# A change to a kernel

A Trainium2 kernel in raw Bass. Each change is traced through the code before it is run; then its result is given, and at the end why.

## The inputs

From the reference program:

~~~python
D_MODEL = 1024
BATCH = 1
SEQ = 256
DEPTH = 1
DEC_BATCH = 8
DEC_SEQ = 1
PAST_LEN = 256
PAGE_SIZE = 128
N_HEADS = 16
N_KV_HEADS = 8
HEAD_DIM = 64
ATT_WIDTH = N_HEADS * HEAD_DIM
KV_WIDTH = N_KV_HEADS * HEAD_DIM
Q_BLOCK = 128
FORGET_BIAS_INIT = 3.0
SSM_EXPAND = 2
D_INNER = SSM_EXPAND * D_MODEL
SSM_HEAD_DIM = 64
SSM_HEADS = D_INNER // SSM_HEAD_DIM
SSM_GROUPS = 4
D_STATE = 128
CONV_WIDTH = 4
CONV_DIM = D_INNER + 2 * SSM_GROUPS * D_STATE
SSD_CHUNK = 128
N_EXPERTS = 16
N_EXPERT_GROUPS = 4
EXPERTS_PER_GROUP = N_EXPERTS // N_EXPERT_GROUPS
TOP_K = 2
D_FF_EXPERT = D_MODEL // 2
IN_SIZES = (ATT_WIDTH, KV_WIDTH, KV_WIDTH, N_HEADS, D_INNER, CONV_DIM, SSM_HEADS, D_MODEL, D_MODEL)
IN_DIM = ATT_WIDTH + 2 * KV_WIDTH + N_HEADS + D_INNER + CONV_DIM + SSM_HEADS + 2 * D_MODEL
EPS = 1e-6
kernel_name = 'fox_ssd_gated_moe_adaln_decode_step'
~~~

The reference program's inputs, by name, type and shape:

~~~text
x_prompt: float32 [1, 256, 1024]
x_sample: float32 [8, 1, 1024]
cache_k: float32 [1, 20, 128, 8, 64]
cache_v: float32 [1, 20, 128, 8, 64]
cache_logf: float32 [1, 20, 128, 16]
state_ssm: float32 [1, 8, 32, 64, 128]
state_conv: float32 [1, 8, 3, 3072]
page_table: int32 [8, 2]
c_prompt: float32 [1, 1024]
c_sample: float32 [8, 1024]
w_mod: float32 [1, 1024, 6144]
b_mod: float32 [1, 6144]
g_norm1: float32 [1, 1024]
g_norm2: float32 [1, 1024]
w_in: float32 [1, 1024, 9264]
b_f: float32 [1, 16]
g_q: float32 [1, 64]
g_k: float32 [1, 64]
conv_w: float32 [1, 4, 3072]
conv_b: float32 [1, 3072]
dt_bias: float32 [1, 32]
a_log: float32 [1, 32]
d_skip: float32 [1, 32]
g_ssm: float32 [1, 2048]
w_pa: float32 [1, 1024, 1024]
w_pb: float32 [1, 2048, 1024]
w_o: float32 [1, 1024, 1024]
w_router: float32 [1024, 16]
b_router: float32 [16]
w_gate: float32 [1, 16, 1024, 512]
w_up: float32 [1, 16, 1024, 512]
w_down: float32 [1, 16, 512, 1024]
~~~

## The kernel

This version passes the check below. Parts that the changes do not touch are left out, as marked.

~~~python
import concourse.bass as bass
from concourse import mybir
from contextlib import ExitStack
F32 = mybir.dt.float32
BF16 = mybir.dt.bfloat16
I32 = mybir.dt.int32
ALU = mybir.AluOpType
ACT = mybir.ActivationFunctionType
AX = mybir.AxisListType
D = 1024
NP, NS = 256, 8
T = NP + NS
NC = NS + 1
KD = D // 128
NH, NKV, HD = 16, 8, 64
PAGE, NPG = 128, 2
KVW = NKV * HD
DI, SH, SG, NST = 2048, 32, 4, 128
CD = DI + 2 * SG * NST
NCB = CD // 128
NXB = DI // 128
HB = SH + NH
NE, EPG, NG, FF = 16, 4, 4, 512
EPS = 1e-6
COL_K, COL_V, COL_F = D, D + KVW, D + 2 * KVW
COL_Z = COL_F + NH
COL_X = COL_Z + DI
COL_DT = COL_X + CD
COL_G = COL_DT + SH
IN_DIM = COL_G + 2 * D
TOK = [(0, 128), (128, 128), (256, NS)]
SW = 256
SLOT = KD * SW
NSLOT = 6
NBANK = 7
BLK = 64
XW = 3 + NP + 4 * NS
XO = XW - 3
def build(nc, t):
    ctx = ExitStack()
    with ctx:
        def sb(name, shape, dt=F32):
            return ctx.enter_context(nc.sbuf_tensor(name, shape, dt))
        def sem(name):
            return ctx.enter_context(nc.semaphore(name))
# ... lines 46 to 63 left out
        thr = sb("round_limits", [1, 4])
        epsc = sb("eps_col", [128, 1])
        vec = sb("vectors", [128, 200])
        gqk = sb("qk_gain", [128, 2])
# ... lines 68 to 86 left out
        exo = sb("expanded", [128, NXB, 2 * NS + 1])
        sm2 = sb("small", [128, 64])
        fdw = sb("head_work", [HB, 3, T])
        mrow = sb("mod_rows", [128, SW])
        stT = sb("conv_states", [128, NCB, 24])
        zsS = sb("z_samples", [128, NXB, NS])
        ARENA = 14464
        ar = sb("arena", [128, ARENA])
        at = [0]
        def part(n):
            o = at[0]
            at[0] += n
            assert at[0] <= ARENA, at[0]
            return ar[:, o:o + n]
        qkT = part(12 * T).rearrange("p (c t) -> p c t", c=12)
        vtok = part(3 * KVW).rearrange("p (a f) -> p a f", a=3)
# ... lines 103 to 105 left out
        pbT = part(4 * 384)
        pb = pbT[:, 0:768].rearrange("p (s k) -> p s k", s=2)
        pT = pbT[:, 768:1536].rearrange("p (s k) -> p s k", s=2)
        vT = pbT[:, 0:4 * T].rearrange("p (c t) -> p c t", c=4)
# ... lines 110 to 140 left out
        gT = ar[:, 0:16 * T].rearrange("p (c t) -> p c t", c=16)
        mslot = [ar[:, 4224 + i * 4096:4224 + (i + 1) * 4096] for i in range(2)] + [yq[:, 0:4096]] + \
                [ring[:, i * 4096:(i + 1) * 4096] for i in range(3)]
        def blocks(a, n):
            return u[:].rearrange("p c t -> p (c t)")[:, a:a + n]
        h2tok = blocks(0, 3 * D).rearrange("p (a d) -> p a d", a=3)
        xg = blocks(3 * D, 2 * D).rearrange("p (k s) -> p k s", k=KD)
# ... lines 148 to 151 left out
        gact = ar[:, 2592:3104]
        aT = ar[:, 3104:3616].rearrange("p (k s) -> p k s", k=4)
        mr = ar[:, 4224 + 2 * 4096:ARENA]
        lgT = mr[:, 0:T]
        def rows3(o, n=NE):
            return mr[:, o:o + 3 * n].rearrange("p (a e) -> p a e", a=3)
        lg, cmb, asg, rank, prg = (rows3(264 + 48 * i) for i in range(5))
        rt = [rows3(504 + 12 * i, 4) for i in range(12)]
# ... lines 160 to 163 left out
        Y = attT
        yout = yq[:, 0:3 * D].rearrange("p (a d) -> p a d", a=3)
        banks = [ctx.enter_context(nc.psum_tensor(f"bank{i}", [128, 512], F32)) for i in range(8)]
        sbank = banks[7]
        jobs = [("cT",), ("vecs",)] + [("xt", a, f) for a in range(3) for f in range(2)]
        jobs += [("ssq", 0), ("mod", 0), ("modt", 0), ("cst", 0), ("cst", 1), ("mod", 1), ("modt", 1), ("fd",)]
# ... lines 170 to 201 left out
        for i, j in enumerate(merge):
            if i % 3 == 2 and i // 3 < NS:
                jobs += [("ssm", i // 3)]
            jobs += [j]
        jobs += [("yn",)]
        jobs += [("pb", i) for i in range(8)] + [("o", i) for i in range(8)]
        jobs += [("ssq", 1), ("lr",), ("lt",)] + [("ht", a, f) for a in range(3) for f in range(2)] + [("rk",)]
        late = [("yt", a, f) for f in range(2) for a in range(3)]
        NOBANK = {"ss", "ssm", "sc"}
# ... lines 211 to 221 left out
        def slots_of(j):
            k = j[0]
            if k == "mod":
                return [("mod", 4 * j[1] + i) for i in range(4)]
            if k in ("q", "k", "v", "xbc", "z", "g"):
                base = {"q": 0, "k": COL_K, "v": COL_V, "xbc": COL_X, "z": COL_Z, "g": COL_G}[k]
                return [("in", base + SW * (j[1] // 2))]
            if k in ("pa", "o"):
                return [(k, j[1] // 2)]
            if k == "pb":
                return [(k, j[1] // 2, 0), (k, j[1] // 2, 1)]
            return []
        loads, last_user = [], {}
        for j in jobs:
            for s in slots_of(j):
                if s not in last_user:
                    loads.append(s)
                last_user[s] = j
        narrow = range(jobs.index(("z", 0)), jobs.index(("y", 1, 7)) + 1)
        slot_at, slot_count, arrived_at, held_by, before = {}, [0] * NSLOT, {}, {}, {}
        z_over = {}
        order = list(range(NSLOT))
        for s in loads:
# ... lines 245 to 247 left out
            if user in narrow:
                order = [i for i in order if i < 4] + [4, 5]
            slot_count[r] += 16 * (4 if s[0] == "pa" else 4 if s[0] == "in" and s[1] < D else 1)
            slot_at[s], arrived_at[s] = r, slot_count[r]
            before[s] = held_by.get(r)
            if r >= 4 and user < narrow[0]:
                z_over[r] = s
            held_by[r] = s
        slot_full = [sem(f"slot_full{i}") for i in range(NSLOT)]
        def slot(s):
            r = slot_at[s]
            return ring[:, r * SLOT:(r + 1) * SLOT].rearrange("p (k n) -> p k n", k=KD)
        small_in = sem("conditions_and_vectors_landed")
        x_in = sem("x_landed")
# ... lines 262 to 335 left out
        kv_full = [sem(f"cache_page_landed{i}") for i in range(4)]
        st_full = [sem(f"state_landed{i}") for i in range(2)]
        st_out = [sem(f"state_stored{i}") for i in range(2)]
        o_fs = sem("ssm_prompt_stored")
        moe_full = [sem(f"expert_matrix_landed{i}") for i in range(6)]
        def stepper(eng, own):
            n = {}
            def link(ins, s=own):
                n[s.name] = n.get(s.name, 0) + 1
                ins.then_inc(s, 1)
                eng.wait_ge(s, n[s.name])
            return link
        def filled(eng, j):
            b, n = bank_of[j]
            eng.wait_ge(bank_filled[b], n)
            return banks[b]
        def release(eng, ins, j):
            b, n = bank_of[j]
            ins.then_inc(bank_read[b], 1)
            eng.wait_ge(bank_read[b], n)
        def read_out(eng, j):
            b, n = bank_of[j]
            eng.wait_ge(bank_read[b], n)
        wmod = t["w_mod"].rearrange("o (k p) n -> p (o k) n", p=128)
        win = t["w_in"].rearrange("o (k p) n -> p (o k) n", p=128)
        wpa = t["w_pa"].rearrange("o (m h s d) n -> (o h) s d m n", h=2, s=2, d=HD)
        wpb = t["w_pb"].rearrange("o (k p) n -> p (o k) n", p=128)
        wo = t["w_o"].rearrange("o (k p) n -> p (o k) n", p=128)
        wg = t["w_gate"].rearrange("o e (k p) n -> (o e) p k n", p=128)
        wu = t["w_up"].rearrange("o e (k p) n -> (o e) p k n", p=128)
        wdn = t["w_down"].rearrange("o e (k p) n -> (o e) p k n", p=128)
        ck = t["cache_k"].rearrange("o g k h d -> (o g) k (h d)")
        cv = t["cache_v"].rearrange("o g k h d -> (o g) k (h d)")
        clf = t["cache_logf"].rearrange("o g k h -> (o g) k h")
        st_d = t["state_ssm"].rearrange("o b (c h) p n -> (o b) (h p) c n", h=2)
        so_d = t["ssm_sample"].rearrange("o b (c h) p n -> (o b) (h p) c n", h=2)
        fs_d = t["ssm_prompt"].rearrange("o b (c h) p n -> (o b) (h p) c n", h=2)
        bc_d = t["bc_scratch"]
        block = ctx.enter_context(nc.Block())
        @block.sync
        def _(sp):
            xp = t["x_prompt"].rearrange("o q d -> (o q) d")
            sp.dma_start(xin[:, 0, :], xp[0:128, :]).then_inc(x_in, 16)
            sp.dma_start(xin[:, 1, :], xp[128:256, :]).then_inc(x_in, 16)
            sp.dma_start(xin[0:NS, 2, :], t["x_sample"].rearrange("b o d -> (b o) d")).then_inc(x_in, 16)
            sp.dma_start(wfd[:, :, 0:SH], win[:, :, COL_DT:COL_DT + SH]).then_inc(late_in, 16)
            sp.dma_start(wfd[:, :, SH:HB], win[:, :, COL_F:COL_F + NH]).then_inc(late_in, 16)
            sp.dma_start(wr[:], t["w_router"].rearrange("(k p) e -> p k e", p=128)).then_inc(late_in, 16)
            for h in range(2):
                sp.dma_start(gqk[64 * h:64 * h + 64, 0:1], t["g_q"].rearrange("o d -> d o")).then_inc(late_in, 16)
                sp.dma_start(gqk[64 * h:64 * h + 64, 1:2], t["g_k"].rearrange("o d -> d o")).then_inc(late_in, 16)
            sp.dma_start(hcol[0:SH, 0:1], t["dt_bias"].rearrange("o d -> d o")).then_inc(late_in, 16)
            sp.dma_start(hcol[SH:HB, 0:1], t["b_f"].rearrange("o d -> d o")).then_inc(late_in, 16)
            sp.dma_start(hcol[0:SH, 1:2], t["a_log"].rearrange("o d -> d o")).then_inc(late_in, 16)
            sp.dma_start(hcol[0:SH, 2:3], t["d_skip"].rearrange("o d -> d o")).then_inc(late_in, 16)
            sp.dma_start(brow[:], t["b_router"].rearrange("(d o) -> d o", o=1)).then_inc(late_in, 16)
            sp.wait_ge(small_in, 16 * 8)
            stored = 0
            def store_states(j):
                nonlocal stored
                while stored < NS and jobs.index(("ssm", stored)) < jobs.index(j):
                    sp.wait_ge(st_new, 2 * stored + 2)
                    sp.dma_start(so_d[stored], sst[stored % 2].rearrange("p (c n) -> p c n", c=NXB))\
                      .then_inc(st_out[stored % 2], 16)
                    stored += 1
            for s in loads:
                if before[s]:
                    store_states(last_user[before[s]])
                    b, use = bank_of[last_user[before[s]]]
                    sp.wait_ge(bank_filled[b], use)
                    if z_over.get(slot_at[s]) == before[s]:
                        sp.wait_ge(zg_done, NXB // 2)
                r, dst, c0 = slot_at[s], slot(s), SW * s[1]
                if s[0] == "mod":
                    sp.dma_start(dst, wmod[:, :, c0:c0 + SW]).then_inc(slot_full[r], 16)
                elif s[0] == "in" and s[1] < D:
                    for q in range(2):
                        for h in range(2):
                            o, c = HD * (2 * q + h), s[1] + HD * (2 * h + q)
                            sp.dma_start(dst[:, :, o:o + HD], win[:, :, c:c + HD]).then_inc(slot_full[r], 16)
                elif s[0] == "in":
                    sp.dma_start(dst, win[:, :, s[1]:s[1] + SW]).then_inc(slot_full[r], 16)
                elif s[0] == "o":
                    sp.dma_start(dst, wo[:, :, c0:c0 + SW]).then_inc(slot_full[r], 16)
                elif s[0] == "pb":
                    sp.dma_start(dst, wpb[:, KD * s[2]:KD * s[2] + KD, c0:c0 + SW]).then_inc(slot_full[r], 16)
                else:
                    dv = dst.rearrange("p (m s) n -> p s m n", s=2)
                    for h in range(2):
                        for q in range(2):
                            sp.dma_start(dv[64 * h:64 * h + 64, q], wpa[h, q, :, :, c0:c0 + SW])\
                              .then_inc(slot_full[r], 16)
            def experts(it, j):
                for i, w in enumerate((wg, wu, wdn)):
                    if it is not None:
                        sp.wait_ge((gate_done, up_done, down_done)[i], it * 2 + 1 if i == 2 else it + 1)
                    else:
                        if i == 0:
                            for q in range(2):
                                sp.wait_ge(st_out[q], 16 * (NS // 2))
                            sp.wait_ge(y_sq, 1)
                        bk, use = bank_of[("pb" if i == 1 else "o", 7)]
                        if i:
                            sp.wait_ge(bank_filled[bk], use)
                    for e in range(2):
                        s = 2 * i + e
                        if it is None and s == 3:
                            bk, use = bank_of[("o", 7)]
                            sp.wait_ge(bank_filled[bk], use)
                        sp.dma_start(mslot[s].rearrange("p (k n) -> p k n", k=KD if i < 2 else FF // 128),
                                     w[2 * j + e]).then_inc(moe_full[s], 16)
            store_states(("o", 7))
            experts(None, 0)
            with sp.Fori(1, NE // 2) as j:
                experts(j, j)
            sp.wait_ge(rk_ready, 1)
            rounds = sp.value_load(rounds_sb[0:1, 0:1], min_val=1, max_val=5)
            with sp.If(rounds > 1):
                with sp.Fori(1, rounds) as r:
                    with sp.Fori(0, NE // 2) as j:
                        experts(r * 8 + j, j)
            for j in late:
                a, f, (t0, n) = j[1], j[2], TOK[j[1]]
                read_out(sp, j)
                dst = t["y_prompt"].rearrange("o q d -> (o q) d")[t0:t0 + n] if a < 2 else \
                    t["y_sample"].rearrange("b o d -> (b o) d")
                sp.dma_start(dst[:, 512 * f:512 * f + 512], yout[0:n, a, 512 * f:512 * f + 512]).then_inc(o_y, 16)
            sp.wait_ge(o_y, 16 * 6)
            sp.wait_ge(o_fs, 64)
            sp.wait_ge(o_small, 16 * 5)
            sp.wait_ge(o_k, 48)
            sp.wait_ge(o_tail, 16 * 12)
        @block.gpsimd
        def _(pool):
            link = stepper(pool, pool_step)
            g = nc.gpsimd
            link(g.memset(ident[:], 0.0))
            link(g.affine_select(out=ident[:], in_=ident[:], compare_op=ALU.not_equal, fill=1.0, base=0,
                                 pattern=[[-1, 128]], channel_multiplier=1), consts)
            link(g.memset(cT[:], 0.0), consts)
            link(g.memset(onesf[:], 1.0))
            link(g.memset(epsc[:], EPS))
            link(g.memset(blk[:], 0.0))
            link(g.memset(blk[0:64, 0:64], 1.0))
            link(g.memset(blk[64:128, 64:128], 1.0), consts)
            link(g.memset(qbd[:], 0.0), qbd_zero)
            link(g.memset(ntri[:], -1.0))
            link(g.affine_select(out=ntri[:], in_=ntri[:], compare_op=ALU.is_ge, fill=0.0, base=-128,
# ... lines 484 to 511 left out
            def page(i):
                return pool.value_load(pgs[0:1, bass.ds(i, 1)], min_val=0, max_val=ck.shape[0] - 1)
            with pool.Fori(0, NS) as b:
                for q in range(NPG):
# ... lines 516 to 518 left out
            for kind, cache in enumerate((ck, cv)):
                for b in range(NS):
                    if kind == 1 or b >= 4:
                        bk, use = bank_of[("sk", b - 4, 1) if kind == 0 else ("sk", b + 4, 1) if b < 4 else ("so", 0)]
                        pool.wait_ge(bank_filled[bk], use)
                    with pool.Fori(0, NPG) as q:
# ... lines 525 to 543 left out
            def load_state(b):
                if b >= 2:
                    pool.wait_ge(st_prod, b - 1)
                pool.dma_start(bc[b % 2], bc_d[b:b + 1, :].to_broadcast([128, 2 * SG * NST]))\
                    .then_inc(bc_full[b % 2], 16)
                if b >= 2:
                    pool.wait_ge(st_out[b % 2], 16 * (b // 2))
                pool.dma_start(sst[b % 2].rearrange("p (c n) -> p c n", c=NXB), st_d[b]).then_inc(st_full[b % 2], 16)
            for b, j in enumerate((("y", 1, 7), ("fs", 3))):
                bk, use = bank_of[j]
# ... lines 554 to 571 left out
        def _(act):
# ... lines 573 to 577 left out
            o = 0
            for name, n in (("b_mod", 48), ("g_norm1", 8), ("g_norm2", 8), ("g_ssm", 16), ("conv_b", 24)):
                act.dma_start(vrow[o:o + n, 0, :], t[name].rearrange("o (k p) -> (o k) p", p=128)).then_inc(small_in, 16)
                o += n
            act.dma_start(vrow[0:96, 1, :], t["conv_w"].rearrange("o w (k p) -> (o w k) p", p=128)).then_inc(small_in, 16)
            act.dma_start(csin[0:24, :], t["state_conv"].rearrange("o b w c -> (o b w) c")).then_inc(st_in, 16)
            act.dma_start(pgs[:], t["page_table"].rearrange("(o b) g -> o (b g)", o=1)).then_inc(pt_in, 16)
            act.wait_ge(small_in, 16 * 8)
            link(fn(crow[0:NC, :], crow[0:NC, :], ACT.Silu), cond_ready)
            def shifted(i):
                for c in range(KD):
                    act.wait_ge(hs_ready, KD * i + c + 1)
                    fn(hT[:, c, 0:NP], u[:, c, 0:NP], ACT.Identity, bias=modT[:, 24 * i + c, NS:NC]).then_inc(h_ready, 1)
            def conv_silu(i):
                act.wait_ge(conv_ready, i + 1)
                link(fn(u[:, i, 0:NP], cacc[:, i % 2, 0:NP], ACT.Silu))
                link(fn(u[:, i, NP:T], cacc[:, i % 2, NP + 3:XO:4], ACT.Silu), u_ready)
            for j in jobs:
                k = j[0]
                if k == "sp":
                    conv_silu(NCB - 1)
                    act.wait_ge(ss_max, 1)
                    link(fn(ps_s, sbank[:, 0:257], ACT.Exp, bias=sm2[:, 8:9], accum_out=sm2[:, 9:10]), ss_exp)
                if k == "lt":
                    act.wait_ge(asg_ready, 1)
                    link(fn(lg, lg, ACT.Exp), rk_exp)
                ps = filled(act, j) if k in ("mod", "ssq", "q", "k", "qn", "kn", "v", "kt", "vt", "pt", "o2", "xbc",
                                             "sk", "sp", "so", "ct", "bs", "bt", "s1", "fs", "z", "g", "yp", "yn",
                                             "ht") else None
                if k == "mod":
                    release(act, fn(mrow[:], ps[:, 0:SW], ACT.Copy), j)
                elif k == "ssq":
                    act.wait_ge(consts, 3)
                    release(act, fn(rs[:, 0, :], ps[:, 0:T], ACT.Sqrt, bias=epsc[:], scale=1.0 / D), j)
                    if j[1] == 1:
                        shifted(1)
                elif k == "fd":
                    shifted(0)
                    read_out(act, j)
                    link(fn(fdw[:, 0, :], fd[:], ACT.Abs))
                    link(fn(hcol[0:SH, 1:2], hcol[0:SH, 1:2], ACT.Exp))
                    link(fn(fdw[:, 0, :], fdw[:, 0, :], ACT.Exp, scale=-1.0), fd_exp)
                    act.wait_ge(fd_sp, 1)
                    for c in range(2):
                        cols = slice(128 * c, 128 * c + 128)
                        link(fn(fdw[0:SH, 1, cols], acsT[0:SH, cols], ACT.Exp,
                                bias=acsT[0:SH, 128 * c + 127:128 * c + 128], scale=-1.0))
                    link(fn(fdw[0:SH, 2, 0:128], fdw[0:SH, 2, 0:128], ACT.Exp))
                    link(fn(ex[:, NS:2 * NS], ex[:, NS:2 * NS], ACT.Exp), fd_e)
                elif k == "ft":
                    read_out(act, j)
                    act.dma_start(t["logf_prompt"].rearrange("o b (a p) h -> p (o b a) h", p=128),
                                  lft[:, 0:2, :]).then_inc(o_small, 16)
                    act.dma_start(t["logf_sample"].rearrange("o b q h -> (o b q) h"), lft[0:NS, 2, :])\
                       .then_inc(o_small, 16)
                elif k in ("q", "k"):
                    release(act, fn(qkT[:, j[1] + (8 if k == "k" else 0), :], ps[:, 0:T], ACT.Copy), j)
                elif k in ("qn", "kn"):
                    if k == "qn":
                        act.wait_ge(qk_ready, 1 + j[1] // 4)
                    release(act, fn(rs[:, j[1] % 4, :], ps[:, 0:T], ACT.Sqrt, bias=epsc[:], scale=1.0 / HD), j)
                elif k == "v":
                    release(act, fn(vT[:, j[1], :], ps[:, 0:T], ACT.Copy), j)
                elif k in ("kt", "vt"):
                    a, (t0, n) = j[1], TOK[j[1]]
                    o, kind = (ktok[0:n, :], "k") if k == "kt" else (vtok[0:n, a, :], "v")
                    if k == "kt" and a:
                        act.wait_ge(o_k, 16 * a)
                    release(act, fn(o, ps[0:n, :], ACT.Copy), j)
                    dst = t[f"{kind}_prompt" if a < 2 else f"{kind}_sample"].rearrange("o b q h d -> (o b q) (h d)")
                    act.dma_start(dst[t0:t0 + n, :] if a < 2 else dst, o).then_inc(o_k if k == "kt" else o_small, 16)
                elif k == "s":
                    p = j[2]
                    act.wait_ge(s_max, 2 * j[1] + p + 1)
                    for q, (lo, hi) in enumerate(((0, 128), (128, 384))):
                        link(fn(pb[:, p, lo:hi], pb[:, p, lo:hi], ACT.Exp, bias=sm2[:, 4 * p + q:4 * p + q + 1],
                                accum_out=sm2[:, 4 * p + 2 + q:4 * p + 3 + q]), s_exp if q else act_step)
                elif k == "pt":
                    release(act, fn(pT[:, j[2], :], ps[:, 0:384], ACT.Copy), j)
# ... lines 657 to 694 left out
                elif k == "ab":
                    a, b = j[1], j[2]
                    if a == 1:
                        filled(act, j)
                        if b >= 2:
                            filled(act, ("y", 1, b - 2))
                        link(fn(ce[:, b % 2, :], banks[bank_of[j][0]][:], ACT.Exp), et_ready)
                    read_out(act, j)
                    link(fn(wd[:, b % 2, :], wd[:, b % 2, :], ACT.Exp), seg_exp)
                elif k == "fs":
                    i = j[1]
# ... lines 706 to 708 left out
                elif k == "z":
                    i = j[1]
                    if i == 0:
                        for w in z_over.values():
                            filled(act, last_user[w])
                    link(fn(zb[:, i, :], ps[:, 0:NP], ACT.Silu))
                    release(act, fn(zsS[:, i, :], ps[:, NP:T], ACT.Silu), j)
                elif k == "ssm":
                    b = j[1]
                    if b == 0:
                        filled(act, ("fs", 3))
                    act.wait_ge(bc_full[b % 2], 16 * (b // 2 + 1))
                    for c in range(NXB):
                        if b and c % 8 == 0:
                            act.wait_ge(st_new, 2 * b - 1 + c // 8)
                        ins = fn(bx[:, NST * c:NST * c + NST], bc[b % 2][:, NST * (c // 4):NST * (c // 4) + NST], ACT.Copy,
# ... lines 725 to 731 left out
                elif k == "yp":
                    release(act, fn(rs[:, j[1], 0:NP], ps[:, 0:NP], ACT.Sqrt, bias=epsc[:], scale=SG / DI), j)
                elif k == "yn":
                    release(act, fn(sm2[:, 32:64], ps[:, 0:32], ACT.Sqrt, bias=epsc[:], scale=SG / DI), j)
                elif k == "ht":
                    a, f, n = j[1], j[2], TOK[j[1]][1]
                    release(act, fn(h2tok[0:n, a, 512 * f:512 * f + 512], ps[0:n, :], ACT.Copy), j)
            def pair(it, t, p):
                act.wait_ge(gate_done, it + 2)
                act.wait_ge(act_ready, it + 1)
                fn(gact, banks[0][:], ACT.Silu).then_inc(silu_ready, 1)
                if p == 0:
                    act.wait_ge(selT_done, t + 2)
                    fn(selT[:, 0, :], banks[2][:, 0:T], ACT.Copy)
                    fn(selT[:, 1, :], banks[3][:, 0:T], ACT.Copy).then_inc(selT_ready, 1)
                act.wait_ge(actT_done, it + 1)
                fn(aT.rearrange("p k s -> p (k s)"), banks[4][:], ACT.Copy).then_inc(actT_ready, 1)
                for q in range(2):
                    act.wait_ge(down_done, it * 2 + (q + 2))
                    fn(outs[:, 512 * q:512 * q + 512], banks[2 + q][:], ACT.Copy).then_inc(out_ready, 1)
            act.wait_ge(rk_ready, 1)
            rounds = act.value_load(rounds_sb[0:1, 0:1], min_val=1, max_val=5)
# ... lines 754 to 761 left out
        def _(dve):
# ... lines 763 to 768 left out
            def square(c):
                v.tensor_tensor(u[:, c, :], xT[:, c, :], xT[:, c, :], ALU.mult).then_inc(sq_ready, 1)
            def normed(i):
                gv, sc, sh = norm_of[i]
                link(v.scalar_tensor_tensor(gsc[:], modT[:, sc:sc + KD, :], 1.0,
                                            vec[:, gv:gv + KD].unsqueeze(2).to_broadcast([128, KD, NC]),
                                            ALU.add, ALU.mult))
                for c in range(KD):
                    v.scalar_tensor_tensor(u[:, c, 0:NP], xT[:, c, 0:NP], gsc[:, c, NS:NC], rs[:, 0, 0:NP],
                                           ALU.mult, ALU.mult).then_inc(hs_ready, 1)
                hs = hT[:, :, NP:T]
                link(v.tensor_tensor(hs, xT[:, :, NP:T], gsc[:, :, 0:NS], ALU.mult))
                link(v.tensor_tensor(hs, hs, rs[:, 0:1, NP:T].to_broadcast([128, KD, NS]), ALU.mult))
                link(v.tensor_tensor(hs, hs, modT[:, sh:sh + KD, 0:NS], ALU.add), h_samples)
            def weigh(a, b):
                dve.wait_ge(seg_exp, 8 * a + b + 1)
                w3 = wd[:, b % 2, :].rearrange("p (h k) -> p h k", h=4)
                link(v.tensor_tensor(w3, w3, cbm[:, b // 2:b // 2 + 1, :].to_broadcast([128, 4, 128]), ALU.mult), w_ready)
            def state_sum(b):
                dve.wait_ge(st_prod, b + 1)
                link(v.tensor_reduce(yT[:, :, NP + b], prod.rearrange("p (c n) -> p c n", c=NXB), AX.X, ALU.add), st_red)
            def first_max(src, m, best, tmp):
                m3 = m.unsqueeze(2).to_broadcast([128, 3, 4])
                link(v.tensor_reduce(m, src, AX.X, ALU.max))
                link(v.tensor_tensor(best, src, m3, ALU.is_equal))
                link(v.tensor_tensor(best, best, w4[:].unsqueeze(1).to_broadcast([128, 3, 4]), ALU.mult))
                link(v.tensor_reduce(tmp, best, AX.X, ALU.max))
                link(v.tensor_tensor(best, best, tmp.unsqueeze(2).to_broadcast([128, 3, 4]), ALU.is_equal))
# ... lines 797 to 830 left out
            for j in jobs:
# ... lines 832 to 839 left out
                elif k == "modt":
                    ps, o = filled(dve, j), KD * j[1]
                    for q in range(2):
# ... lines 843 to 845 left out
                        if q:
                            release(dve, ins, j)
                        else:
                            link(ins)
                    if j[1] == 1:
                        normed(0)
                elif k == "xt":
                    ps, a, f, (t0, n) = filled(dve, j), j[1], j[2], TOK[j[1]]
                    release(dve, v.tensor_copy(xT[:, 4 * f:4 * f + 4, t0:t0 + n],
                                               ps[:, 0:4 * n].rearrange("p (q t) -> p q t", q=4)), j)
                    if a == 2 and f == 1:
                        for c in range(KD):
                            square(c)
# ... lines 859 to 868 left out
                elif k == "fd":
# ... lines 870 to 890 left out
                    for c in range(2):
# ... lines 892 to 894 left out
                        link(v.tensor_tensor_scan(acsT[SH:HB, cols], onesf[SH:HB, :], fd[SH:HB, cols],
                                                  acsT[SH:HB, 127:128] if c else 0.0, ALU.mult, ALU.add))
                    link(v.tensor_scalar(w2[0:SH, 0:128], onesf[0:SH, :], acsT[0:SH, 255:256], None, ALU.mult))
                    link(v.tensor_copy(ex[:, 0:NS], fd[0:SH, NP:T]))
# ... lines 899 to 911 left out
                elif k in ("kn", "qn"):
                    c0 = 8 if k == "kn" else 4 * (j[1] // 4)
                    base = j[1] - j[1] % 4
                    if j[1] % 4 == 0:
# ... lines 916 to 918 left out
                    elif j[1] % 4 == 3:
                        for i in range(4):
                            read_out(dve, (k, base + i))
                        link(v.reciprocal(rs[:], rs[:]))
                        col = gqk[:, 1:2] if k == "kn" else gqk[:, 0:1]
                        link(v.scalar_tensor_tensor(qkT[:, c0:c0 + 4, :], qkT[:, c0:c0 + 4, :], col, rs[:],
                                                    ALU.mult, ALU.mult), qk_ready)
# ... lines 926 to 932 left out
                elif k == "s":
                    ps, p = filled(dve, j), j[2]
                    release(dve, v.tensor_tensor(pb[:, p, :], ps[:, 0:384], cmask[:], ALU.add), j)
                    for q, (lo, hi) in enumerate(((0, 128), (128, 384))):
                        link(v.tensor_reduce(sm2[:, 4 * p + q:4 * p + q + 1], pb[:, p, lo:hi], AX.X, ALU.max, negate=True),
                             s_max if q else dve_step)
                elif k == "sc":
                    p = j[2]
                    dve.wait_ge(s_exp, 2 * j[1] + p + 1)
                    link(v.reciprocal(sm2[:, 4 * p + 2:4 * p + 4], sm2[:, 4 * p + 2:4 * p + 4]))
                    for q, (lo, hi) in enumerate(((0, 128), (128, 384))):
                        link(v.tensor_scalar(pb[:, p, lo:hi], pb[:, p, lo:hi], sm2[:, 4 * p + 2 + q:4 * p + 3 + q], None,
                                             ALU.mult), p_ready if q else dve_step)
                elif k == "xbc":
                    i, x = j[1], xa[:, j[1] % 2, :]
# ... lines 948 to 956 left out
                    for w in range(1, 4):
                        link(v.scalar_tensor_tensor(acc, x[:, w:w + XO], vec[:, 104 + 24 * w + i:105 + 24 * w + i], acc,
                                                    ALU.mult, ALU.add), conv_ready if w == 3 else dve_step)
                elif k == "sk" and j[2] == 1:
                    filled(dve, j)
                    link(v.tensor_copy(ktb[:, j[1] % 2, :, 256], qkT[:, 8:12, NP + j[1]]), kcol_ready)
                elif k == "sp":
                    dve.wait_ge(ss_done, 1)
                    link(v.tensor_reduce(sm2[:, 8:9], sbank[:, 0:257], AX.X, ALU.max, negate=True), ss_max)
                    dve.wait_ge(ss_exp, 1)
                    link(v.reciprocal(sm2[:, 9:10], sm2[:, 9:10]))
# ... lines 968 to 1023 left out
                elif k == "ssm":
                    b = j[1]
                    dve.wait_ge(st_full[b % 2], 16 * (b // 2 + 1))
                    for c in range(NXB):
                        if c % 8 == 0:
# ... lines 1029 to 1097 left out
            def select(t, q):
                dve.wait_ge(selT_done, t + 1)
                for w, m in enumerate((asg, cmb)):
                    for e in range(4):
                        for a in range(3):
                            col = bass.ds(q * 4 + e, 1)
                            ins = v.tensor_scalar(sel[:, w, a, BLK * e:BLK * e + BLK], iota[:], rank[:, a, col], m[:, a, col],
                                                  ALU.is_equal, ALU.mult)
                    ins.then_inc((sel_ready, selw_ready)[w], 1)
            def gathered(t):
                for s in range(4):
                    dve.wait_ge(gath_filled, t * 4 + (s + 1))
                    v.tensor_copy(xg[:, 2 * s:2 * s + 2, :], banks[(7, 4)[s % 2]][:].rearrange("p (k s) -> p k s", k=2))\
                        .then_inc(xg_ready, 1)
            def multiply(it):
                dve.wait_ge(silu_ready, it + 2)
                dve.wait_ge(up_done, it + 2)
                v.tensor_tensor(hact, gact, banks[1][:], ALU.mult).then_inc(act_ready, 1)
            def combined(it):
                dve.wait_ge(comb_read, it * 8 + 1)
                for c in range(KD):
                    dve.wait_ge(comb_filled, it * 8 + (c + 1))
                    v.tensor_tensor(Y[:, c, :], Y[:, c, :], banks[5 + c % 2][:, 0:T], ALU.add).then_inc(comb_read, 1)
            def four(r, q, last):
                it = r * 8 + q * 2
                multiply(it)
                if not last:
                    select(r * 4 + (q + 1), q + 1)
                multiply(it + 1)
                combined(it)
                if not last:
                    gathered(r * 4 + (q + 1))
                combined(it + 1)
# ... lines 1131 to 1147 left out
        def _(pe):
# ... lines 1149 to 1151 left out
            def start(j):
                b, n = bank_of[j]
                if n > 1:
                    pe.wait_ge(bank_read[b], n - 1)
                return banks[b]
            def done(ins, j):
                ins.then_inc(bank_filled[bank_of[j][0]], 1)
            def landed(s):
                pe.wait_ge(slot_full[slot_at[s]], arrived_at[s])
            def flip(out, x):
                k = x.shape[0]
                return tr(out, x, ident[0:k, 0:k])
            for j in jobs:
                k = j[0]
                ps = start(j) if j in bank_of else None
                if k == "cT":
                    pe.wait_ge(consts, 1)
# ... lines 1169 to 1221 left out
                elif k in ("kn", "qn"):
                    pe.wait_ge(qk_sq, 1 if k == "kn" else 2 + j[1] // 4)
                    ins = mm(ps[:, 0:T], blk[:], u[:, j[1] % 4, :], start=True, stop=True)
                elif k == "kt":
# ... lines 1226 to 1244 left out
                elif k == "pt":
                    p = j[2]
                    pe.wait_ge(p_ready, 2 * j[1] + p + 1)
                    for q in range(3):
                        ins = flip(ps[:, 128 * q:128 * q + 128], pb[:, p, 128 * q:128 * q + 128])
                elif k == "o2":
                    c = j[1]
# ... lines 1252 to 1264 left out
                elif k == "ss":
# ... lines 1266 to 1270 left out
                    for m in range(4):
                        o = 128 * (4 * b + m)
                        mm(sbank[:, 0:257], qbd[:, o:o + 128], ktb[:, b % 2, m, :], start=b == 0 and m == 0, stop=False)
                    if b == NS - 1:
                        pe.wait_ge(lf_in, 16 * NS * NPG)
# ... lines 1276 to 1286 left out
                elif k == "so":
# ... lines 1288 to 1291 left out
                    for q in range(NPG + 1):
                        for bb in range(4):
                            c = 16 * (4 * hf + bb)
                            w, x = ((psT[:, q, c:c + 32], kvr[:, bb, q, :]) if q < NPG else
                                    (pn[0:NS, c:c + 32], vtok[0:NS, 2, :]))
                            ins = mm(ps[32 * bb:32 * bb + 32, :], w, x, start=q == 0, stop=q == NPG,
# ... lines 1298 to 1354 left out
                elif k == "fs":
# ... lines 1356 to 1358 left out
                    for q in range(4):
                        c = 4 * i + q
                        for a in range(2):
                            ins = mm(ps[:, 128 * q:128 * q + 128], xe[:, a, 128 * c:128 * c + 128],
                                     btok[:, a, 128 * i:128 * i + 128], start=a == 0, stop=a == 1)
                elif k in ("ssm", "sc"):
                    continue
                elif k == "pa":
# ... lines 1367 to 1379 left out
                elif k == "yn":
                    pe.wait_ge(y_sq, 1)
                    ins = mm(ps[:, 0:32], onesf[:], sm2[:, 0:32], start=True, stop=True)
                elif k == "pb":
                    i = j[1]
                    for s in slots_of(j):
                        landed(s)
                    for c in range(NXB):
                        if i == 0 and c == 0:
                            pe.wait_ge(y_ready, SG + 1)
                        w = slot(("pb", i // 2, c // KD))[:, c % KD, 128 * (i % 2):128 * (i % 2) + 128]
                        ins = mm(ps[:, 0:T], w, yT[:, c, :], start=c == 0, stop=c == NXB - 1)
                elif k == "o":
# ... lines 1393 to 1413 left out
                elif k == "rk":
                    pe.wait_ge(asg_ready, 2)
                    for a in range(4):
                        for b in range(min(a + 1, 3)):
                            n = TOK[b][1]
                            ins = mm(ps[:, NE * a:NE * a + NE], (striu if a == b else onesb)[0:n, :], asb[0:n, b, :],
                                     start=b == 0, stop=b == min(a, 2))
                done(ins, j)
            for b in range(NBANK):
                pe.wait_ge(bank_read[b], at_moe[b])
            pe.wait_ge(rk_ready, 1)
            def gather(t):
                pe.wait_ge(sel_ready, t + 1)
                for s in range(4):
                    pe.wait_ge(xg_ready, t * 4 + (s + 1))
                    for k in range(2):
                        c = 2 * s + k
                        for a, (t0, n) in enumerate(TOK):
                            ins = mm(banks[(7, 4)[s % 2]][:, 256 * k:256 * k + 256], h2tok[0:n, a, 128 * c:128 * c + 128],
                                     sel[0:n, 0, a, :], start=a == 0, stop=a == 2)
                    ins.then_inc(gath_filled, 1)
            def gate_up(it, p):
                for i, sig in enumerate((gate_done, up_done)):
                    for e in range(2):
                        pe.wait_ge(moe_full[2 * i + e], (it + 1) * 16)
                    for c in range(KD):
                        for e in range(2):
                            w = mslot[2 * i + e].rearrange("p (k n) -> p k n", k=KD)
                            ins = mm(banks[i][BLK * e:BLK * e + BLK, :], xg[:, c, BLK * (2 * p + e):BLK * (2 * p + e + 1)],
                                     w[:, c, :], start=c == 0, stop=c == KD - 1, tile_position=(0, BLK * e))
                    ins.then_inc(sig, 1)
            def down(it):
                pe.wait_ge(act_ready, it + 2)
                for q in range(4):
                    ins = flip(banks[4][:, 128 * q:128 * q + 128], hact[:, 128 * q:128 * q + 128])
                ins.then_inc(actT_done, 1)
                for e in range(2):
                    pe.wait_ge(moe_full[4 + e], (it + 1) * 16)
                pe.wait_ge(actT_ready, it + 1)
                for q in range(2):
                    for c in range(4):
                        for e in range(2):
                            r = slice(BLK * e, BLK * e + BLK)
                            w = mslot[4 + e].rearrange("p (k n) -> p k n", k=4)
                            ins = mm(banks[2 + q][r, :], aT[:, c, r], w[:, c, 512 * q:512 * q + 512], start=c == 0,
                                     stop=c == 3, tile_position=(0, BLK * e))
                    ins.then_inc(down_done, 1)
            def combine(it, p):
                for c in range(KD):
                    if c % 4 == 0:
                        pe.wait_ge(out_ready, it * 2 + (c // 4 + 1))
                    pe.wait_ge(comb_read, it * 8 + max(c, 1))
                    mm(banks[5 + c % 2][:, 0:T], outs[:, 128 * c:128 * c + 128], selT[:, p, :], start=True, stop=True)\
                        .then_inc(comb_filled, 1)
            def four(r, q, last):
                t, it = r * 4 + q, r * 8 + q * 2
                pe.wait_ge(xg_ready, t * 4 + 6)
                gate_up(it, 0)
                pe.wait_ge(selw_ready, t + 1)
                for p in range(2):
                    for a, (t0, n) in enumerate(TOK):
                        ins = flip(banks[2 + p][:, t0:t0 + n], sel[0:n, 1, a, 128 * p:128 * p + 128])
                ins.then_inc(selT_done, 1)
                pe.wait_ge(selT_ready, t + 1)
                down(it)
                gate_up(it + 1, 1)
                combine(it, 0)
                down(it + 1)
                if not last:
                    gather(t + 1)
                combine(it + 1, 1)
            rounds = pe.value_load(rounds_sb[0:1, 0:1], min_val=1, max_val=5)
            with pe.Fori(0, rounds) as r:
                gather(r * 4)
                with pe.Fori(0, NE // 4 - 1) as q:
                    four(r, q, False)
                four(r, NE // 4 - 1, True)
            for j in late:
                a, f, (t0, n) = j[1], j[2], TOK[j[1]]
                pe.wait_ge(yfin, 4 * f + 5)
                ps = start(j)
# ... lines 1495 to 1497 left out
OUTS = [("y_prompt", (1, NP, D)), ("y_sample", (NS, 1, D)), ("k_prompt", (1, 1, NP, NKV, HD)),
# ... lines 1499 to 1501 left out
def kernel(**inputs):
# ... lines 1503 to 1507 left out
    for name, x in inputs.items():
        a = np.ascontiguousarray(x)
        arrays["in_" + name] = a
        t[name] = nc.dram_tensor("in_" + name, a.shape, mybir.dt.from_np(a.dtype), kind="ExternalInput").ap()
    for name, shape in OUTS:
        t[name] = nc.dram_tensor("out_" + name, shape, F32, kind="ExternalOutput").ap()
    t["bc_scratch"] = nc.dram_tensor("bc_scratch", (NS, 2 * SG * NST), F32, kind="Internal").ap()
    build(nc, t)
    r = run_bass_kernel_spmd(nc, [arrays], core_ids=[0])
    return tuple(r.results[0]["out_" + name] for name, _ in OUTS)
~~~

## The check

Each version is built for the chip and then run in the instruction-level simulator with its race detector on. The run must end, and the outputs must be finite and agree with the reference within bounds. A version can fail by a data race, a semaphore race, a deadlock, NaN or inf, wrong values, a read of memory that it has not written, or a refusal by the build. The simulator fills memory that was never written with NaN and refuses most reads of bytes that still belong to an earlier tile. The race detector takes semaphore waits and drains, with what follows from them, as order. Queue order serves between TensorE's matmuls and transposes, except in the row-tile case below; on another engine it does not order a compute instruction's write after an earlier compute instruction's read, whatever the distance. It also counts as data races, when nothing orders them, two engines on one PSUM bank and 32-partition quadrant, reads included; two matmuls from different row tiles of one tiling mode into one bank and quadrant; and two Pool instructions in which different Q7 cores both read or both write the same 16 partitions, the cores being counted from each operand's start partition. A wait on an engine's compute instruction covers its earlier compute instructions. Most reads of SBUF or PSUM bytes last written under another tensor's name are refused, padding included.

## Change 1, to the kernel above

~~~diff
--- before.py
+++ after.py
@@ -371,6 +371,8 @@
         so_d = t["ssm_sample"].rearrange("o b (c h) p n -> (o b) (h p) c n", h=2)
         fs_d = t["ssm_prompt"].rearrange("o b (c h) p n -> (o b) (h p) c n", h=2)
         bc_d = t["bc_scratch"]
+        def down_slot(q):
+            return mslot[4 + q].rearrange("p (e k n) -> p e k n", e=2, k=FF // 128)
         block = ctx.enter_context(nc.Block())
         @block.sync
         def _(sp):
@@ -391,16 +393,21 @@
             sp.dma_start(brow[:], t["b_router"].rearrange("(d o) -> d o", o=1)).then_inc(late_in, 16)
             sp.wait_ge(small_in, 16 * 8)
             stored = 0
-            def store_states(j):
+            def store_states(n):
                 nonlocal stored
-                while stored < NS and jobs.index(("ssm", stored)) < jobs.index(j):
+                while stored < n:
                     sp.wait_ge(st_new, 2 * stored + 2)
                     sp.dma_start(so_d[stored], sst[stored % 2].rearrange("p (c n) -> p c n", c=NXB))\
                       .then_inc(st_out[stored % 2], 16)
                     stored += 1
             for s in loads:
+                if s == ("pb", 0, 0):
+                    store_states(NS - 2)
+                    for i in range(2):
+                        sp.wait_ge(st_full[i], 16 * (NS // 2))
                 if before[s]:
-                    store_states(last_user[before[s]])
+                    done_jobs = jobs[:jobs.index(last_user[before[s]])]
+                    store_states(sum(j[0] == "ssm" for j in done_jobs))
                     b, use = bank_of[last_user[before[s]]]
                     sp.wait_ge(bank_filled[b], use)
                     if z_over.get(slot_at[s]) == before[s]:
@@ -442,9 +449,14 @@
                         if it is None and s == 3:
                             bk, use = bank_of[("o", 7)]
                             sp.wait_ge(bank_filled[bk], use)
-                        sp.dma_start(mslot[s].rearrange("p (k n) -> p k n", k=KD if i < 2 else FF // 128),
-                                     w[2 * j + e]).then_inc(moe_full[s], 16)
-            store_states(("o", 7))
+                        if i < 2:
+                            sp.dma_start(mslot[s].rearrange("p (k n) -> p k n", k=KD), w[2 * j + e])\
+                              .then_inc(moe_full[s], 16)
+                        else:
+                            for x in range(2):
+                                sp.dma_start(down_slot(e)[:, x], w[2 * j + x][:, :, 512 * e:512 * e + 512])\
+                                  .then_inc(moe_full[s], 16)
+            store_states(NS)
             experts(None, 0)
             with sp.Fori(1, NE // 2) as j:
                 experts(j, j)
@@ -611,6 +623,7 @@
                     release(act, fn(rs[:, 0, :], ps[:, 0:T], ACT.Sqrt, bias=epsc[:], scale=1.0 / D), j)
                     if j[1] == 1:
                         shifted(1)
+                        link(fn(sm2[:, 24:25], epsc[:], ACT.Exp))
                 elif k == "fd":
                     shifted(0)
                     read_out(act, j)
@@ -1447,15 +1460,13 @@
                 for q in range(4):
                     ins = flip(banks[4][:, 128 * q:128 * q + 128], hact[:, 128 * q:128 * q + 128])
                 ins.then_inc(actT_done, 1)
-                for e in range(2):
-                    pe.wait_ge(moe_full[4 + e], (it + 1) * 16)
                 pe.wait_ge(actT_ready, it + 1)
                 for q in range(2):
+                    pe.wait_ge(moe_full[4 + q], (it + 1) * 32)
                     for c in range(4):
                         for e in range(2):
                             r = slice(BLK * e, BLK * e + BLK)
-                            w = mslot[4 + e].rearrange("p (k n) -> p k n", k=4)
-                            ins = mm(banks[2 + q][r, :], aT[:, c, r], w[:, c, 512 * q:512 * q + 512], start=c == 0,
+                            ins = mm(banks[2 + q][r, :], aT[:, c, r], down_slot(q)[:, e, c, :], start=c == 0,
                                      stop=c == 3, tile_position=(0, BLK * e))
                     ins.then_inc(down_done, 1)
             def combine(it, p):
~~~

### Trace

1. The hunks, in order.
 - `down_slot(q)`: a 4-D view `p (e k n)` of `mslot[4 + q]`, with e=2 and k=4.
 - `store_states(n)`: takes a count where it took a job.
 - The loads loop, at `("pb", 0, 0)`: `store_states(NS - 2)` and two waits on `st_full[i]`. The later call passes the number of `ssm` jobs in `done_jobs`.
 - `experts`: for i=2, four DMAs replace two, incrementing `moe_full[4]` and `moe_full[5]`. The final store call becomes `store_states(NS)`.
 - ACT, `ssq` 1: one more `Exp` from `epsc` into `sm2[:, 24:25]`.
 - PE `down`: the two `moe_full` waits move into the q loop with threshold `(it + 1) * 32`, and the weight operand becomes `down_slot(q)[:, e, c, :]`.

2. Shape of the view. `mslot[4]` is `ring[:, 4096:8192]` and `mslot[5]` is `ring[:, 8192:12288]`. The ring's slots span 6 × 2048 = 12288 elements, so both fit. 4096 / (2·4) leaves n = 512. The destination `down_slot(e)[:, x]` is [128, 4, 512]. The source `w[2 * j + x][:, :, 512 * e:512 * e + 512]` has p=128, k = 512/128 = 4 and 512 columns of 1024. The shapes agree, and j stays the loop register as before. The last dimension is contiguous on both sides, 512 elements, and the partitions are dim 0 of the SBUF side.

3. Are the right values multiplied? The old operand was expert e, k block c, columns 512q onward, taken from slot 4+e. The new one is slot 4+q, expert e, block c. The DMA with e=q and x=e wrote exactly those columns of expert 2j+e. `aT[:, c, r]` is unchanged, so the product is the same.

4. Can a wait on `moe_full[4 + q]` be met early? Two DMAs share the semaphore, and the Trainium skill's DMA page warns that with DMAs in flight on one semaphore an intermediate count does not say which has landed. For it=0 both DMAs total 32 and the wait is for 32, so both are complete. For it=1 the count must reach 64. Can trip 1's DMAs be issued before PE passes the wait for 32? SP waits `down_done >= it*2+1` = 3. ACT's `down_done, it * 2 + (q + 2)` asks for 2 and 3 at it=0, so the count begins at 1 and 3 means both q halves of trip 0 have finished. Both PE waits precede the second of those increments. For it=7 the threshold is 256, and SP waits for 15 = 1 + 2·7 before issuing. In a second round it=8 wants 288 while SP waits for 17. Every wait sees only its own trips' increments.

5. Is a slot overwritten while still read? The same `down_done` wait covers all four DMAs, since it stands before `for e in range(2)`. At the first load, `bank_of[("o", 7)]` is awaited for i=2 before any of them. The last ring reader is done by then, including slots 2 to 5, which `mslot[4]` and `mslot[5]` overlay.

6. What else hung on the moved PE waits? With q=0, PE now needs only `moe_full[4]`. It reads only `down_slot(0)` there. With q=1 it first waits on `moe_full[5]`. `banks[2 + q]` must have been copied out by ACT: for a trip's second `down`, `combine(it, 0)` lies between and waits `out_ready`, both halves by c=4. Before the first `down` of a quad, `selT_ready` is awaited. The output rows BLK*e and `tile_position=(0, BLK*e)` did not change, so the two accumulation groups in a bank lie on different quadrants, which the skill's PSUM page states are independent.

7. Does the new `store_states` count agree with the old rule? Before, state b was stored if its `ssm` job stood before the given job. The `ssm` jobs are appended in order 0..7, so the number of them in `jobs[:index]` selects the same set. Calls with a smaller n than `stored` do nothing. `store_states(NS)` at the end covers 6 and 7 if they are still waiting. Each store keeps `st_new >= 2*stored+2`.

8. Could SP block for ever at `("pb", 0, 0)`? Loads run in job order, so all weights of earlier jobs have been issued. SP stores 0 to 5 in turn, the last after `st_new >= 12`. Pool's `load_state(6)` wants `st_out[0] >= 48`, met by states 0, 2 and 4. `load_state(7)` wants `st_out[1] >= 48`, met by 1, 3 and 5. It also wants `st_prod >= 6`, which belongs to sample 5. Then `st_full[0]` and `st_full[1]` each reach 4·16 = 64 = `16 * (NS // 2)`. With `NS - 3` stored, state 7 would never be fetched; `NS - 2` is just enough.

9. Might some step toward sample 7 need a `pb` weight? Only PE waits on `slot_full`, and it does so for `pb` after `yn` in its queue. The `ssm` jobs all stand before `yn` on ACT and DVE, and PE skips them. Pool's lines 554-571 are left out. State 7 must in any case arrive for DVE's `ssm` 7, which precedes DVE's `pb` and `o` work. The printed waits form no cycle.

10. The added `Exp`. Does it read something unwritten? `epsc` is memset by Pool before the third `consts` increment, and `act.wait_ge(consts, 3)` stands in this branch. `link` waits on ACT's own step count, computed in Python, so the extra increment is counted.

11. Column 24 lies inside `sm2[:, 0:32]`, which PE reads at `yn`: `mm(ps[:, 0:32], onesf[:], sm2[:, 0:32], ...)`. Could the write race with that read? ACT handled `yn` earlier through `filled`, so PE's `yn` matmul is complete before `ssq` 1. DVE's writes precede `y_sq`, which PE waits for, so they are ordered too. ACT's own `yn` output is 32:64, disjoint. Lines 1029-1097 of DVE, where `sm2` might be used again, are left out; no printed line touches column 24 after `yn`.

12. Weighing. Nothing found becomes a fault. The riskiest new access is PE's read of `down_slot(q)` filled by two DMAs on one semaphore. It is closed by `pe.wait_ge(moe_full[4 + q], (it + 1) * 32)` with SP's `down_done` wait of `it * 2 + 1`. A late use of `sm2` column 24 in unprinted lines is the remaining doubt. The forecast is a run that ends with matching outputs.

Verdict before the run: it passes the check (chance of passing: 88 in 100).

### Result

The version passed the check.

## Why change 1 passed

A near version deadlocked:

~~~text
DeadlockException: Deadlock detected!
simulate(): machine quiescent with 10 timeline(s) still parked — deadlock:
  Core 0: PL waits for SP, SP waits for PL.
  The program has branches, so an instruction said to be still to come may never run.
  Core 0: PL is stuck at I-1188 (DMACopy, kernel.py:561): state_stored1 (Sem204) is 32 and must be >= 48. SP I-229 (DMACopy, kernel.py:400) would add 16, but comes 1 instruction after I-228, where SP is stuck; 1 more instruction would add to it.
  Core 0: SP is stuck at I-228 (EventSemaphore, just before kernel.py:400): state_landed1 (Sem202) is 48 and must be >= 64. PL I-1188 (DMACopy, kernel.py:561) would add 16, but PL is stuck at it.
[cut]
~~~

From that version to this one:

~~~diff
--- before.py
+++ after.py
@@ -394,7 +394,7 @@
             sp.wait_ge(small_in, 16 * 8)
             stored = 0
-            def store_states(j):
+            def store_states(n):
                 nonlocal stored
-                while stored < NS and jobs.index(("ssm", stored)) < jobs.index(j):
+                while stored < n:
                     sp.wait_ge(st_new, 2 * stored + 2)
                     sp.dma_start(so_d[stored], sst[stored % 2].rearrange("p (c n) -> p c n", c=NXB))\
@@ -403,8 +403,10 @@
             for s in loads:
                 if s == ("pb", 0, 0):
+                    store_states(NS - 2)
                     for i in range(2):
                         sp.wait_ge(st_full[i], 16 * (NS // 2))
                 if before[s]:
-                    store_states(last_user[before[s]])
+                    done_jobs = jobs[:jobs.index(last_user[before[s]])]
+                    store_states(sum(j[0] == "ssm" for j in done_jobs))
                     b, use = bank_of[last_user[before[s]]]
                     sp.wait_ge(bank_filled[b], use)
@@ -455,5 +457,5 @@
                                 sp.dma_start(down_slot(e)[:, x], w[2 * j + x][:, :, 512 * e:512 * e + 512])\
                                   .then_inc(moe_full[s], 16)
-            store_states(("o", 7))
+            store_states(NS)
             experts(None, 0)
             with sp.Fori(1, NE // 2) as j:
~~~

The likeliest break was SP's new wait at `if s == ("pb", 0, 0):`, where `sp.wait_ge(st_full[i], 16 * (NS // 2))` asks each state semaphore for 64, that is, for all four loads of its buffer. Pool issues the loads of states 6 and 7 only after `pool.wait_ge(st_out[b % 2], 16 * (b // 2))`, which asks for 48: three stores out of each buffer. Those stores are SP's own, so they must stand ahead of SP's wait. `store_states(NS - 2)` puts states 0 to 5 there; each store waits on `st_new`, and the sixth needs 12.

The near version lacked that line. Its message shows Pool stopped with state_stored1 at 32, needing 48, and SP stopped with state_landed1 at 48, needing 64; the missing store, SP I-229, stands one instruction after SP's wait I-228. Buffer 1 had stored states 1 and 3, while state 5's store lay behind the wait. State_landed0 had evidently been met, since SP was at the second wait. The deciding rule comes from the code and the message: an engine runs its waits in program order, so an increment queued behind its own wait cannot release it.

The trace in hindsight. The forecast was right. Step 8 decided it: three stores per buffer give 48, and the loads then reach 64. Its aside that with `NS - 3` state 7 would never be fetched also holds: states 0 to 4 leave `st_out[1]` at 32, the near version's value. Step 9 rested partly on Pool's left-out lines, and step 11 on the left-out DVE lines that might use `sm2`; the pass settles both for the simulator. The double-DMA count of step 4 also stood in the run; that the simulator accepted it settles nothing about the chip.

To carry over. When a wait is added on one queue for loads that another engine issues, count the increments those loads need first, and check that every one produced by the waiting queue is issued ahead of the new wait.
